# A change to a kernel

A Trainium2 kernel in raw Bass. Each change is traced through the code before it is run; then its result is given, and at the end why.

## The inputs

From the reference program:

~~~python
D_MODEL = 1024
BATCH = 1
SEQ = 512
DEPTH = 2
N_BRANCH = 4
MIX_W = D_MODEL // N_BRANCH
HEAD_DIM = 64
BLOCK = 128
A_HEADS = MIX_W // HEAD_DIM
A_KV = A_HEADS // 2
WINDOW = 128
B_HEADS = MIX_W // HEAD_DIM
B_KV = B_HEADS // 2
ROPE_THETA = 10000.0
GRID_W = 64
C_VDIM = HEAD_DIM
C_DIM = C_VDIM // 2
C_HEADS = MIX_W // C_VDIM
C_KV = C_HEADS // 2
D_HEADS = 4
D_KDIM = MIX_W // D_HEADS
D_VDIM = MIX_W // D_HEADS
CHUNK = 64
N_META = 16
FRONT = (-N_META) % BLOCK
META_END = FRONT + N_META
N_BUCKETS = 32
MAX_DIST = 128
D_FF = -(-(8 * D_MODEL) // (3 * 256)) * 256
RMS_EPS = 1e-6
MASK_VALUE = -1e30
F_FLOOR = 1e-30
IN_TOTAL = sum(IN_WIDTHS)
DEPTH_2 = 1
D_MIX = D_MODEL
D_ATTN = D_MIX // 2
N_Q_HEADS = D_ATTN // HEAD_DIM
N_KV_HEADS = 2
Q_PER_KV = N_Q_HEADS // N_KV_HEADS
BLOCK_2 = WINDOW
D_SSM = D_MIX - D_ATTN
SSM_GROUP = 16
N_SSM_GROUPS = D_SSM // SSM_GROUP
STATE = 64
D_KV = N_KV_HEADS * HEAD_DIM
D_IN = D_ATTN + 2 * D_KV + D_SSM
N_MOD = 9
EPS = 1e-6
def setup_inputs(seed=0):
    out = dict(first_inputs(seed))
    for name, value in second_inputs(seed + 1).items():
        if name != "x":
            out[name + "_2"] = value
    return out
def setup_inputs(seed=0):
    import zlib
    import numpy as np
    out = dict(_drawn_inputs(seed))
    spreads = {}
    factors = {'attn_sink': 8.0,
     'qk_norm_q': 8.0,
     'qk_norm_k': 8.0,
     'g_pre_ff1_2': 5.242,
     'g_post_ff1_2': 7.494,
     'g_pre_mix_2': 3.354,
     'g_post_mix_2': 4.084,
     'attn_sinks_2': 16.856,
     'ssm_a_re_2': 64.0,
     'ssm_a_im_2': 30.728,
     'ssm_log_step_2': 38.936,
     'ssm_b_re_2': 41.84,
     'ssm_b_im_2': 46.504,
     'ssm_c_re_2': 45.928,
     'ssm_c_im_2': 42.96,
     'ssm_b_glu_2': 22.33,
     'g_attn_out_2': 5.579,
     'g_ssm_out_2': 6.019,
     'g_pre_ff2_2': 5.651,
     'g_post_ff2_2': 8.0}
    for name, (base, spread) in spreads.items():
        noise = np.random.default_rng([zlib.crc32(name.encode()), seed]).standard_normal(out[name].shape)
        drawn = base * np.exp(spread * noise) if base else spread * noise
        out[name] = __import__('jax').numpy.asarray(drawn.astype(out[name].dtype))
    for name, factor in factors.items():
        out[name] = (out[name] * factor).astype(out[name].dtype)
    return out
~~~

## The kernel

This version passes the check below. Parts that the changes do not touch are left out, as marked.

~~~python
from contextlib import ExitStack
import numpy as np
import concourse.bass as bass
from concourse import mybir
F32 = mybir.dt.float32
F32R = mybir.dt.float32r
ALU = mybir.AluOpType
ACT = mybir.ActivationFunctionType
AX = mybir.AxisListType.X
P = 128
D = 1024
KT = D // P
# ... lines 13 to 29 left out
NB = 3
# ... lines 31 to 35 left out
HALF = 64
# ... lines 37 to 69 left out
    row = np.where(pos < META, -1, (pos - META) // 64).astype(np.float32)
# ... lines 71 to 111 left out
def layout(v):
    v = {k: np.asarray(a) for k, a in v.items()}
    f32 = np.float32
    rows = lambda a: np.broadcast_to(a.reshape(1, -1), (P, a.size))
    cols = lambda a: a.reshape(-1, P).T
    consts, onehot, band, alibi = constants()
    def slots(w, cols=CG):
# ... lines 119 to 187 left out
    def __init__(self, n, terms, pieces, rows=P, loads=(), split=False):
        self.n, self.terms, self.pieces, self.rows, self.loads, self.split = n, terms, pieces, rows, loads, split
        self.buf, self.turn, self.bank = n % NB, n // NB, 0
class Load:
    def __init__(self, n, src, kts, cols=CG, s=None):
        self.n, self.src, self.kts, self.slot, self.turn, self.done = n, src, kts, n % NS, n // NS, None
        self.cols, self.s, self.raw, self.after = cols, s, None, None
# ... lines 195 to 198 left out
ENTRIES = [(k, META, L) for k in range(NFULL)] + [(k, a, z) for a, z in SPANS for k in range(NFULL, KT)]
# ... lines 200 to 204 left out
def build(nc, ins, out_dram):
    with ExitStack() as ctx:
# ... lines 207 to 209 left out
        def rounded(name, place=None):
            at, cols = places[place or name]
# ... lines 212 to 225 left out
        T = sb("temps", KT * L)
# ... lines 227 to 230 left out
        PS = ctx.enter_context(nc.psum_tensor("acc", [P, 8, 512], F32))
# ... lines 232 to 235 left out
        def part(t, names, name, rows=P):
# ... lines 237 to 390 left out
        S = {n: sem(n) for n in names}
        lin_full = [sem(f"lin_full{b}") for b in range(NB)]
# ... lines 393 to 396 left out
        jobs, loads, splits = [], [], []
# ... lines 398 to 407 left out
        def job(terms, pieces, rows=P, use=(), split=False):
# ... lines 409 to 481 left out
        def ffn(n, high_part, wp, wd, pieces, signal, ada=False, scaled=None, bias=None, halves=False, x=None, first=()):
# ... lines 483 to 487 left out
            for half in range(2):
                for i in range(FH * half, FH * half + FH):
# ... lines 490 to 495 left out
                    if ada and 2 <= i < 20:
                        ada_jobs.append(job(None, [(0, 2)]))
                        ada_jobs[-1].freed = mark("mod_ready")
                    pair[0].freed = mark("act_ready") if scaled is None else mark("gate_scaled")
                    pair[1].freed = mark("hidden_ready")
# ... lines 501 to 505 left out
                for i in range(KT):
                    ld = load(wd[half, i], FH, split=True, cols=P)
                    f["down"][half].append(split_job(ld, range(FH), 0, [(HIDH[:, k, :], HIDL[:, k, :]) for k in range(FH)],
                                                     pieces))
                    f["down"][half][-1].freed = mark(signal)
            f["ready"] = [j.freed for j in f["down"][1]]
            if f["first"]:
                f["first"][-1].bank = 1
# ... lines 514 to 517 left out
        for l in range(DEPTH):
# ... lines 519 to 525 left out
            for i, source in enumerate((FAQ, FAQ + 1, FCQ, FCQ + 1, FAK, FCK)):
                ly["w"].append(early(ins["w_fm"][l, source], KT, P))
                ly["fm"].append(split_job(ly["w"][-1], range(KT), 0, xu, FULL))
                if l == 0 and i == 2:
# ... lines 530 to 532 left out
                    for j in bias_jobs:
                        j.freed = mark("row_ready")
            for j in ly["fm"]:
                j.freed = mark("fm_ready")
            ly["tm"] = []
            for i in (0, 1, 5):
                lds = [early(ins["w_tm"][l, i, h], KT // 2, CG) for h in range(2)]
                ly["w"] += lds
                for t, (a, z) in enumerate(TILES[:NT - (l and i == 1)]):
                    j = job([(xh[:, a:z], xl[:, a:z], high(lds[k // 4])[:, k % 4, :], low(lds[k // 4])[:, k % 4, :])
                             for k, (xh, xl) in enumerate(xu)], [(0, CG)], rows=z - a, use=lds, split=True)
                    j.freed = mark("tm_ready")
# ... lines 545 to 553 left out
            for i in (3, 4, 2):
                lds = [load(ins["w_tm"][l, i, h], KT // 2, split=True, at=spare[i][h]) for h in range(2)]
                ly["w"] += lds
                for t in range(NT - (l and i == 3)):
                    fill(tokens=True, group=i, t=t, lds=lds)
            for i in (FDQ, FDQ + 1, FDG, FDG + 1):
                a = 1024 * (i - FDQ)
                ld = load(ins["w_fm"][l, i], KT, split=True, cols=P, at=toep_r[:, a:a + 1024])
# ... lines 562 to 569 left out
            ly["gw"] = [load(ins["w_gb"][l, n, k], KT + 2, split=True, cols=P) for n in range(4) for k in range(KT)]
# ... lines 571 to 575 left out
            for i in range(KT):
                ld = load(ins["w_out"][l, i], KT, split=True, cols=P)
                ly["out"].append(split_job(ld, range(KT), 0, tiles_of(ly["xm"], range(KT)), pieces))
            for j in ly["out"]:
                j.freed = mark("h_done")
            ly["norm_ffn"] = norm(H, [j.freed for j in ly["out"]], range(KT), pieces, None, total=fm_tile(3))
# ... lines 582 to 587 left out
        norm_final = norm(H, h_there, range(KT), TOKENS, "h_done", total=TMP, bank=7, inverse=RFINAL)
# ... lines 589 to 591 left out
        for i in range(6, 10):
            b2["u"] += fm_jobs([load(ins["w_in2"][i], KT, cols=P)], U, TOKENS, (0,))
        b2["u"][-1].bank = 1
        for j in b2["u"]:
            j.freed = mark("fm_ready")
        b2["qkv"] = [load(ins["w_in2"][i], KT, cols=P) for i in range(6)]
        for i, ld in enumerate(b2["qkv"]):
            ld.done = (S["proj_full"], i + 1)
        b2["glu"] = [load(ins["w_glu"][i], 4, cols=P) for i in range(4)]
        for i, ld in enumerate(b2["glu"]):
            ld.done = (S["proj_full"], 6 + i + 1)
        n_attn_ready, n_ssm_ready = [], [mark("ssm_ready") for _ in range(4)]
        b2["n_ssm"] = norm(SSM_Y, n_ssm_ready, range(4), TOKENS, bank=7, to=4)
        b2["n_attn"] = norm(Y, n_attn_ready, range(4), TOKENS, bank=7)
# ... lines 606 to 614 left out
        after_first = len(loads)
        b2["x2"] = [parts(each(U), each(UR), each(T8), n["done"], n["pieces"], bias=mod[:, 48:56]) for n in b2["mix"]["pre"]]
        b2["ffn2"] = ffn(None, T8, ins["w2_pair"], ins["w2_down"], TOKENS, "f_done", halves=True, x=b2["x2"][0], first=b2["first"])
        b2["next"] = loads[after_first:after_first + 2]
# ... lines 619 to 621 left out
        att, groups = [], []
        def attend(kind, l, t, i, mix, a, rows, cells, heads, sink=None):
            if i % 2 == 0:
                groups.append(dict(n=len(groups), mix=mix, a=a, z=a + rows, rows=rows))
            n, last = len(att), att[-1] if att else None
            att.append(dict(n=n, kind=kind, l=l, t=t, i=i % 2, rows=rows, cells=cells, heads=heads, sink=sink,
                            group=groups[-1], cell0=last["cell0"] + len(last["cells"]) if last else 0,
                            marked=kind in "BC", metas=kind != "W",
# ... lines 630 to 636 left out
        def layer_attention(l, kind):
            q, k, v = {"A": (AQ, AK, TAV), "B": (BQ, BK, TBV), "C": (CQ, CK, TCV)}[kind]
            for t, (a, z) in enumerate(TILES[:NT - l]):
# ... lines 640 to 644 left out
                for i in range(2):
                    cells, heads = [], []
                    for j in range(2):
# ... lines 648 to 650 left out
                        for comp in range(2 if kind == "C" else 1):
                            w = 32 if kind == "C" else 64
                            r = slice(64 * j + 32 * comp, 64 * j + 32 * comp + w)
# ... lines 654 to 669 left out
        for ly in layers:
            for kind in "CAB":
                first = len(att)
                layer_attention(ly["l"], kind)
                ly[kind] = (first, len(att))
                ly["groups"] = len(groups)
                if kind == "C":
                    ly["xy"][2]["ready"] = [(S["c_ready"], ly["l"] + 1)] * 2
                else:
                    ly["xy"]["ABC".index(kind)]["ready"] = [(S["y_ready"], len(groups))] * 2
        first2 = len(att)
        for t in range(4):
# ... lines 682 to 684 left out
            for i in range(4):
                cells, heads = [], []
                for j in range(2):
                    r, h = slice(64 * j, 64 * j + 64), i + 4 * j
# ... lines 689 to 692 left out
                attend("W", 0, t, i, 2 * (i // 2), c0, P, cells, heads, sink)
        att2 = (first2, len(att))
        n_attn_ready += [(S["y_ready"], len(groups) - 1)] * 2 + [(S["y_ready"], len(groups))] * 2
# ... lines 696 to 709 left out
        def cell_end(n):
            return att[n]["cell0"] + len(att[n]["cells"])
        def gates_before(f):
            l = int(f["n"] >= FILLS[1])
            return 4 * l + f["n"] - (FILLS[l + 1] - 4)
        def bank_of(c, g):
            return g if c["kind"] == "C" else 2 * (c["n"] % 2) + g
        alone_from = {ly["l"]: ly["B"][0] + 5 for ly in layers}
        def second_bank(n):
# ... lines 719 to 724 stand in the diff
            return 2 * n - (j == 0 and second_bank(n) == 7 and second_bank(n - 1) == 7)
        def bank_user(n):
            k = n - 1 if n and "C" in (att[n]["kind"], att[n - 1]["kind"]) else n - 2
            return cell_end(k) if k >= 0 else 0
        units = [(1, 3), (0, 4), (1, 2), (0, 0), (1, 1), (0, 1), (1, 0), (0, 2), (1, 4), (0, 3)]
# ... lines 730 to 734 left out
        def wait(eng, event):
            eng.wait_ge(event[0], event[1])
# ... lines 737 to 739 left out
        def acc(j, pieces=None):
            pieces = pieces or j.pieces
            return PB[j.buf][0:j.rows, j.bank:j.bank + len(pieces), 0:pieces[0][1] - pieces[0][0]]
# ... lines 743 to 764 left out
        def _(pool):
# ... lines 766 to 857 left out
            def residual_out(ready):
                for i in range(4):
                    wait(pool, ready[2 * i + 1])
# ... lines 861 to 903 left out
        def _(pe):
            mm, turn = nc.tensor.matmul, nc.tensor.transpose
            def split_lin(j, tiles=(), between=None):
                if j.n >= NB:
                    wait(pe, jobs[j.n - NB].freed)
                for ld in j.loads:
                    pe.wait_ge(S["w_low"], ld.s + 1)
                for s, (a, z) in enumerate(j.pieces):
                    for i, (wh, wl, xh, xl) in enumerate(j.terms):
                        if s == 0 and tiles:
                            wait(pe, tiles[i])
# ... lines 915 to 921 left out
            def staged_lin(js, x):
                for stage in range(3):
                    for j in js:
                        if stage == 0:
                            if j.n >= NB:
                                wait(pe, jobs[j.n - NB].freed)
                            pe.wait_ge(S["w_high"], j.loads[0].s + 1)
                        elif stage == 1:
                            pe.wait_ge(S["w_low"], j.loads[0].s + 1)
                        for s, (a, z) in enumerate(j.pieces):
                            for i, (wh, wl, xh, xl) in enumerate(j.terms):
                                if s == 0 and j is js[0] and stage != 1:
                                    wait(pe, x["is_low" if stage else "is_high"][i])
# ... lines 935 to 938 left out
            def half_lin(js, x, half, stages):
                for stage in stages:
                    for j in js:
                        a, z = j.pieces[0]
                        for i in range(4 * half, 4 * half + 4):
                            if j is b2["out"][0] and stage != 1:
                                wait(pe, x["is_low" if stage else "is_high"][i])
                            wh, wl, xh, xl = j.terms[i]
                            last = mm(PB[j.buf][:, 0, 0:z - a], (wh, wl, wh)[stage], (xh, xh, xl)[stage][:, a:z],
                                      start=half == 0 and stage == 0 and i == 0, stop=half == 1 and stage == 2 and i == KT - 1)
                        if half == 1 and stage == 2:
                            last.then_inc(lin_full[j.buf], 1)
            def out_front(js, x, n):
# ... lines 952 to 964 stand in the diff
                if i == 0 and n["n"]:
                    pe.wait_ge(S["mean_read"], n["n"])
                if i == 0 and n["total"] is not None:
                    x = n["total"]
                    pe.wait_ge(S["sq_used"], n["sq0"] + KT - 2)
# ... lines 970 to 972 left out
                    last = mm(n["acc"][:, s, :], mean[P * len(n["tiles"])], x[:, a:z],
                              start=i == 0, stop=i == len(n["tiles"]) - 1)
# ... lines 975 to 1000 left out
            def edge_lin(e, from_=0, tiles=()):
                def inside(i):
                    if i == KT:
                        post_mean(e, 0)
                    elif e["pre"]:
# ... lines 1006 to 1013 left out
            def first_lin(js, xs, e):
                for half, x in enumerate(xs):
                    a, z = x["pieces"][0]
                    for k in range(KT):
                        wait(pe, x["is_high"][k])
                        wait(pe, x["is_low"][k])
                        for j in js:
                            if half == 0 and k == 0:
                                if j.bank == 0:
                                    wait(pe, jobs[j.n - NB].freed)
                                pe.wait_ge(S["w_low"], j.loads[0].s + 1)
                            out, (wh, wl, xh, xl) = PB[j.buf][:, j.bank, a - META:z - META], j.terms[k]
# ... lines 1026 to 1034 left out
            def inputs_lin(js, e):
                for half, (a, z) in enumerate(SPANS):
                    for c, j in enumerate(js):
                        if half == 0:
                            if j.bank == 0:
                                wait(pe, jobs[j.n - NB].freed)
                            for ld in j.loads:
                                pe.wait_ge(w_ready[ld.slot], 16 * (ld.turn + 1))
                        for k, (w, x) in enumerate(j.terms):
                            if c == 0:
                                pe.wait_ge(S["u_shifted"], KT * half + k + 1)
                            last = mm(PB[j.buf][:, j.bank, a - META:z - META], w, x[:, a:z], start=k == 0, stop=k == KT - 1,
# ... lines 1047 to 1054 left out
            def ffn(f, ada=None, ssm=False):
                for half in range(2):
# ... lines 1057 to 1068 left out
                    ready = [u.freed for _, u in f["pairs"][FH * half:FH * half + FH]]
# ... lines 1070 to 1085 left out
            def modulation(i):
                pe.wait_ge(S["ada_summed"], i + 1)
                j = ada_jobs[i]
                wait(pe, jobs[j.n - NB].freed)
# ... lines 1090 to 1093 left out
            def scores(c):
# ... lines 1095 to 1097 left out
                if c["marked"]:
                    if n and att[n - 1]["metas0"]:
                        pe.wait_ge(S["att_ptm"], att[n - 1]["metas0"])
# ... lines 1101 to 1103 left out
                    a = c["group"]["a"]
# ... lines 1105 to 1116 left out
            def turn_probs(c, j):
# ... lines 1118 to 1124 left out
                bank = second_bank(n) if j else 4
                if bank == 7 and second_bank(n - 1) == 4:
                    pe.wait_ge(S["fill_read"], filled_by[0])
                    pe.wait_ge(S["b_heads_ready"], heads_by[0])
                if bank == 5 and second_bank(n - 1) == 4:
                    pe.wait_ge(S["ssm_y"], 4)
                of = lambda i: SB[0:rows, c["kept"] + (2 * i if c["kind"] == "C" else i), :]
                if j == 0 and c["metas"]:
                    if c["metas0"]:
                        pe.wait_ge(S["att_ptm"], c["metas0"])
                    seen = att[n + 1]["marked0"] + att[n + 1]["marked"] if n + 1 < len(att) else 0
                    if seen and n + 1 < made_scores[0]:
                        pe.wait_ge(S["att_meta"], seen)
                    elif c["marked0"] + c["marked"]:
                        pe.wait_ge(S["att_meta"], c["marked0"] + c["marked"])
                    for i in range(2):
                        turn(PS[0:META, 5, P * i:P * i + rows], of(i)[:, 0:META], ident[0:rows, 0:rows])
                for b, (col, v) in enumerate(c["heads"][j]):
                    if v.shape[0] == P:
# ... lines 1144 to 1163 stand in the diff
                k = len(c["heads"][0])
                for b in range(k):
# ... lines 1166 to 1172 stand in the diff
                a, z = TILES[t]
                pe.wait_ge(S["rope_ready"], NT * l + t + 1)
                if NT * l + t:
                    pe.wait_ge(S["b_heads_ready"], NT * l + t)
                pe.wait_ge(S["fill_read"], filled_by[0])
# ... lines 1178 to 1183 left out
            def fill_piece(f):
# ... lines 1185 to 1189 left out
                for ld in f["lds"]:
                    pe.wait_ge(S["w_low"], ld.s + 1)
# ... lines 1192 to 1218 left out
            def gated_step(s):
                if s in GLU_AT:
                    gate_products(GLU_AT.index(s))
                if s == MEAN_AT:
                    pe.wait_ge(S["proj_read"], 10)
                if MEAN_AT <= s < MEAN_AT + 4:
                    mean_tile(b2["n_ssm"], s - MEAN_AT)
            def attention(first, end, turns=None, l=0, gated=False):
                if gated:
                    scores(att[first])
                for n in range(first, end + 2):
                    if n < end and not gated:
                        if n == turns:
                            pe.wait_ge(S["b_heads_ready"], NT * (l + 1))
                        scores(att[n])
                        made_scores[0] = n + 1
                    if first <= n - 2:
                        values(att[n - 2])
                    if first <= n - 1 < end:
                        turn_probs(att[n - 1], 0)
                        if second_bank(n - 1) != 4:
                            turn_probs(att[n - 1], 1)
                    for f in fills_at.get(n, ()) if n < end else ():
                        fill_piece(f)
                    if gated:
                        if n + 1 < end:
                            scores(att[n + 1])
                        gated_step(n - first)
                    if first <= n - 1 < end and second_bank(n - 1) == 4:
                        turn_probs(att[n - 1], 1)
# ... lines 1249 to 1268 left out
            def gate_piece(ly, q):
# ... lines 1270 to 1272 left out
                def terms(out, first, xs, seen=()):
                    for m, (xh, xl) in enumerate(xs):
                        if seen:
                            wait(pe, seen[m])
# ... lines 1277 to 1281 left out
                pe.wait_ge(S["w_low"], ld.s + 1)
# ... lines 1283 to 1290 left out
            def linear_attention(ly):
                l = ly["l"]
                tiles = list(enumerate(TILES))
                pe.wait_ge(S["y_ready"], ly["groups"])
# ... lines 1295 to 1353 left out
                def outputs(n, hp, b, first):
# ... lines 1355 to 1362 left out
                    for i in range(2):
# ... lines 1364 to 1367 left out
                        if rows == P and b == (0 if d == 0 else HALF):
                            far = HALF - b
                            last = mm(PS[lo:lo + HALF, 4, P * hp + far:P * hp + far + w], v, AC[hp][b:b + w, i, :],
# ... lines 1371 to 1421 left out
            def bias_rows():
                pe.wait_ge(S["start_loaded"], 48)
                pe.wait_ge(S["params_loaded"], 16)
                for j in bias_jobs:
                    if j.n >= NB:
                        wait(pe, jobs[j.n - NB].freed)
# ... lines 1428 to 1430 left out
            def first_block():
                for ly in layers:
# ... lines 1433 to 1441 left out
                    wait(pe, ly["tm"][-1][2].freed)
# ... lines 1443 to 1452 left out
            def second_block():
# ... lines 1454 to 1456 left out
                wait(pe, b2["u"][-1].freed)
# ... lines 1458 to 1478 left out
            def state_space():
# ... lines 1480 to 1503 left out
                def outputs(q):
# ... lines 1505 to 1513 left out
                    for j in range(STEP):
                        for c in range(2):
                            for i in range(4):
                                n, r = 4 * q + i, slice(32 * i, 32 * i + 32)
# ... lines 1518 to 1539 left out
        def _(act):
            A = nc.scalar.activation
            def square(n, i):
# ... lines 1543 to 1547 left out
                wait(act, n["ready"][i])
                x = n["total"] if kept and i == 0 else SQ[i % 2]
                A(x[:, a:z], n["src"][:, n["tiles"][i], a:z], ACT.Square).then_inc(S["sq_ready"], 1)
            def root(n, rinv_used=None):
# ... lines 1552 to 1555 left out
                if rinv_used:
                    wait(act, rinv_used)
# ... lines 1558 to 1571 left out
            def empty(j, dst, name, func=ACT.Copy, **kw):
                full(act, j)
                return A(dst, acc(j), func, **kw).then_inc(S[name], 1)
            def high_weights(ld):
# ... lines 1576 to 1581 left out
                A(high(ld), slot(ld), ACT.Copy).then_inc(S["w_high"], 1)
            def advance(ld):
# ... lines 1584 to 1586 left out
                if ld.n + 2 < len(loads) and loads[ld.n + 2].s is not None:
                    high_weights(loads[ld.n + 2])
            def high_tile(p, k):
                if p["ready"]:
                    wait(act, p["ready"][k])
# ... lines 1592 to 1594 left out
                else:
                    A(xh, x, ACT.Copy, scale=p["scale"] if p["gain"] is None else p["gain"][:, k:k + 1]
# ... lines 1597 to 1600 left out
            def ssm_step(i):
# ... lines 1602 to 1611 left out
                if i in TURN_AT:
# ... lines 1613 to 1616 left out
                    for c in range(2):
                        A(STAGE[m % 2][:, 512 * c:512 * c + 512], PS[:, 6 + c, :], ACT.Copy).then_inc(S["bt_staged"], 1)
# ... lines 1619 to 1624 left out
            def edge_squares(e, more=(), front=None, stored=False, ahead=0):
                for i, (k, a, z) in enumerate(ENTRIES):
                    if ahead <= i < NFULL:
                        advance(e["lds"][i])
                    elif NFULL <= i < NFULL + 2:
# ... lines 1630 to 1633 left out
                    elif NFULL + 2 <= i < KT:
# ... lines 1635 to 1644 left out
                    wait(act, e["js"][i].freed)
# ... lines 1646 to 1655 left out
            def shifted(half, at):
                n, (a, z) = b2["ffn1"]["edge"]["pre"][half], SPANS[half]
                for k in at:
                    wait(act, n["done"][k])
                    x = U[:, k, a:z]
                    A(x, x, ACT.Identity, bias=mod[:, 24 + k:25 + k]).then_inc(S["u_shifted"], 1)
            def ffn(f, then=None, ssm=False):
                if f["scaled"]:
                    root(f["norm"])
                elif not f["first"]:
# ... lines 1666 to 1670 left out
                for half in range(2):
                    for i in range(FH * half, FH * half + FH):
                        g, u = f["pairs"][i]
                        if f["scaled"]:
                            gate = two(G[i % 2], f["pieces"])
                            wait(act, g.freed)
                            A(gate, gate, ACT.Silu).then_inc(S["silu_ready"], 1)
                        else:
                            if i >= 2:
                                wait(act, f["pairs"][i - 2][1].freed)
                            empty(g, two(G[i % 2], f["pieces"]), "act_ready", ACT.Silu)
                        advance(g.loads[0])
                        if ssm:
                            ssm_step(i)
                        advance(u.loads[0])
# ... lines 1686 to 1690 left out
                    for i, j in enumerate(f["down"][half]):
                        advance(j.loads[0])
# ... lines 1693 to 1704 left out
            def copy_turned(c, j):
                n, rows = c["n"], c["rows"]
                k = sum(v.shape[0] == P for _, v in c["heads"][j])
# ... lines 1708 to 1710 left out
                A(PT[j][:, 0:k, 0:rows], PS[:, second_bank(n) if j else 4, 0:P * k].rearrange("p (k c) -> p k c", k=k)[:, :, 0:rows], ACT.Copy
                  ).then_inc(S["att_pt"], 1)
                if j == 0 and c["metas"]:
                    A(PTM[:, :, 0:rows], PS[0:META, 5, 0:256].rearrange("p (i c) -> p i c", i=2)[:, :, 0:rows], ACT.Copy
                      ).then_inc(S["att_ptm"], 1)
            def copy_group(c):
# ... lines 1717 to 1723 stand in the diff
                act.wait_ge(S["rope_turned"], NT * l + t + 1)
                if first_head(l, t) == 0:
                    A(dst[:, :, a:z], PS[:, 7, 0:256].rearrange("p (b c) -> p b c", b=2)[:, :, 0:z - a], ACT.Copy,
                      scale=HD ** -0.5)
                if t == NT - 1:
                    for j in range(2):
                        A(MKB[64 * j:64 * j + 64, META * j:META * j + META], PS[64 * j:64 * j + 64, 7, 256:256 + META],
                          ACT.Copy)
                A(BK[:, a:z], PS[:, 7, 256:256 + z - a], ACT.Copy).then_inc(S["b_heads_ready"], 1)
            def copy_fill(f):
                act.wait_ge(S["fill_full"], f["n"] + 1)
                if f["tokens"]:
                    a, z = TILES[f["t"]]
                    c = CG * (f["group"] - 3)
                    dst = VD[0:z - a, f["t"], :] if f["group"] == 2 else TMt[0:z - a, f["t"], c:c + CG]
                    A(dst, PS[0:z - a, 7, 0:CG], ACT.Copy).then_inc(S["fill_read"], 1)
                    return
                a, z = f["cut"]
                if f["tile"] < FDG:
                    A(DQ[f["tile"] - FDQ][:, a:z], PS[:, 7, 0:z - a], ACT.Copy, scale=HD ** -0.5).then_inc(S["fill_read"], 1)
# ... lines 1744 to 1746 left out
            def gated_step(s):
                if s in GLU_AT:
                    i = GLU_AT.index(s)
                    act.wait_ge(S["proj_full"], 6 + i + 1)
                    if i == 0:
                        act.wait_ge(S["half_bias"], 1)
                    if i >= 2:
                        act.wait_ge(S["ssm_ready"], i - 1)
                    A(G[i % 2][:, META:L], PS[:, 7, :], ACT.Tanh, bias=halfbias[:, i:i + 1], scale=0.5
                      ).then_inc(S["proj_read"], 1)
# ... lines 1757 to 1768 left out
                    for k in range(2):
                        square(b2["n_attn"], k)
            def attention(first, end, ly=None, gated=False):
                for n in range(first, end + 2):
                    c = att[n] if n < end else None
                    b = att[n - 1] if first <= n - 1 < end else None
                    cells = len(c["cells"]) if c else 0
                    if cells:
                        exps(c, 0)
                    if cells == 4:
                        exps(c, 1)
                        exps(c, 2)
                    if cells and gated:
                        exps(c, cells - 1)
                    if b:
                        copy_turned(b, 0)
                    if n - 2 >= first and att[n - 2]["i"]:
                        copy_group(att[n - 2])
                    if cells and not gated:
                        exps(c, cells - 1)
                    for f in fills_at.get(n, ()) if n < end else ():
                        copy_fill(f)
                    if gated:
                        gated_step(n - first)
                    if b and not gated:
                        copy_turned(b, 1)
                    if c and c["sink"]:
                        exp_sinks(c)
                    if ly and 0 <= n - ly["turn_step"] < NT:
                        copy_heads(ly["l"], n - ly["turn_step"])
                    if gated:
                        normed_step(n - first)
                    for ld in splits_at.get(n, ()) if n < end else ():
                        high_weights(ld)
                    if ly and 0 <= n - ly["log_step"] < NT:
                        high_log(ly["l"], n - ly["log_step"])
# ... lines 1805 to 1807 left out
            def high_log(l, t):
# ... lines 1809 to 1811 left out
                A(LZH[0:n, t, 0:w], LZ[0:n, t, 0:w], ACT.Copy).then_inc(S["log_high"], 1)
            def gate_splits(ly, i):
# ... lines 1814 to 1817 left out
                elif i < 4:
                    high_tile(ly["xy"][0], i - 2)
            def gate(ly, q):
# ... lines 1821 to 1826 left out
                if q % 2 == 0 and q:
                    high_weights(loads[ld.n + 1])
# ... lines 1829 to 1831 left out
            def linear_attention(ly):
# ... lines 1833 to 1844 left out
                act.wait_ge(S["y_ready"], ly["groups"])
# ... lines 1846 to 1850 left out
                for n, (d, t) in enumerate(units_of[l]):
# ... lines 1852 to 1856 left out
                    A(KF[:, :, 0:rows], PS[:, 5, 256:512].rearrange("p (i t) -> p i t", i=2)[:, :, 0:rows], ACT.Copy
# ... lines 1858 to 1880 left out
            def bias_rows():
                for i, j in enumerate(bias_jobs):
                    full(act, j)
                    A(rowA[:, 389 * i:389 * i + 389], PS[0:8, 2 * j.buf, 0:389], ACT.Copy).then_inc(S["row_ready"], 1)
# ... lines 1885 to 1904 left out
            def first_block():
                for ly in layers:
# ... lines 1907 to 1917 left out
                    for i, j in enumerate(ly["fm"]):
                        source = (FAQ, FAQ + 1, FCQ, FCQ + 1, FAK, FCK)[i]
                        if source == FCK:
                            full(act, j)
                            act.wait_ge(S["marks_cleared"], 2)
                            for g in range(4):
                                r = slice(32 * g, 32 * g + 32)
                                A(MKC[r, META * g:META * g + META], acc(j)[r, 0, 0:META], ACT.Copy)
# ... lines 1926 to 1932 left out
                    for i, t, j in ly["tm"]:
                        full(act, j)
                        acc_t, c = PB[j.buf][0:j.rows, 0, 0:CG], CG * (i % 3)
                        if i < 2:
# ... lines 1937 to 1940 left out
                            if l == 0 and (i, t) in ((0, 2), (0, 3)):
                                act.wait_ge(S["consts_loaded"], 16)
                                m = sums_at[0] + (t - 2) * (sums_at[1] - sums_at[0]) // 2
                                w = slice(m, m + (sums_at[1] - sums_at[0]) // 2)
                                A(con_r[:, w], con[:, w], ACT.Copy).then_inc(S["sums_rounded"], 1)
                            continue
                        A(TMt[0:j.rows, t, TAV:TAV + CG], acc_t, ACT.Copy).then_inc(S["tm_ready"], 1)
# ... lines 1948 to 1954 left out
                    high_weights(ly["out"][1].loads[0])
                    root_table()
                    for i, j in enumerate(ly["out"]):
                        advance(j.loads[0])
# ... lines 1959 to 1967 left out
                def projected(i):
                    act.wait_ge(S["proj_full"], i + 1)
                    if i < 4:
                        ins_ = A(Q2[i][:, META:L], PS[:, 7, :], ACT.Copy, scale=HD ** -0.5)
                    elif i == 4:
                        ins_ = A(K2[:, META:L], PS[:, 7, :], ACT.Copy)
                    else:
                        ins_ = A(V2, PS[:, 7, :].rearrange("p (t c) -> p t c", t=4), ACT.Copy)
# ... lines 1976 to 1979 left out
                for i in range(4):
                    r = slice(32 * i, 32 * i + 32)
                    A(X[r, KD0:KD0 + 2048].rearrange("p (q j c) -> p q j c", q=4, j=STEP)[:, :, :, 32 * i:32 * i + 32],
                      PS[r, 6, :].rearrange("p (q j c) -> p q j c", q=4, j=STEP), ACT.Copy).then_inc(S["kd_ready"], 1)
# ... lines 1984 to 1990 left out
                attention(*att2, gated=True)
# ... lines 1992 to 2004 left out
        def _(dve):
# ... lines 2006 to 2045 left out
            def low_tile(p, k):
                wait(dve, p["is_high"][k])
# ... lines 2048 to 2062 left out
            def low_weights(ld):
                dve.wait_ge(S["w_high"], ld.s + 1)
                V.tensor_tensor(low(ld), slot(ld), high(ld), ALU.subtract).then_inc(S["w_low"], 1)
            def advance(ld):
                if ld.raw is None and ld.n + 2 < len(loads) and loads[ld.n + 2].s is not None:
                    low_weights(loads[ld.n + 2])
# ... lines 2069 to 2076 left out
            def edge_values(e, g, plus, more=(), front=None, ahead=0):
                def total(i):
                    if i in SUMMED:
                        _, a, z = ENTRIES[i]
# ... lines 2081 to 2084 left out
                for i, (k, a, z) in enumerate(ENTRIES):
# ... lines 2086 to 2094 left out
                    elif NFULL <= i < NFULL + 2:
                        low_weights(e["lds"][i + 2])
                    elif NFULL + 2 <= i < KT:
# ... lines 2098 to 2109 left out
            def ffn(f, then, ada=None, l=0, ssm=False, weighted=None, front=None):
# ... lines 2111 to 2113 left out
                for i, (g, u) in enumerate(f["pairs"]):
                    part_of = lambda x: two(x[:, i % FH, :], f["pieces"])
                    hidden = two(G[i % 2], f["pieces"])
                    if f["scaled"]:
# ... lines 2118 to 2120 left out
                        advance(g.loads[0])
# ... lines 2122 to 2126 left out
                    else:
                        wait(dve, g.freed)
                        advance(g.loads[0])
# ... lines 2130 to 2134 left out
                    advance(u.loads[0])
# ... lines 2136 to 2157 left out
                    for k, j in enumerate(f["down"][i // FH]):
# ... lines 2159 to 2167 left out
                        advance(j.loads[0])
# ... lines 2169 to 2223 left out
            def meta_scores(c):
                n, rows, k = c["n"], c["rows"], len(c["cells"])
                out = SB[0:rows, c["kept"]:c["kept"] + k, 0:META]
                if c["kind"] == "C":
                    a, i = c["group"]["a"], c["i"]
# ... lines 2229 to 2239 left out
            def ratios(c):
# ... lines 2241 to 2243 left out
                if n >= 4:
                    dve.wait_ge(S["att_spread"], att[n - 4]["group"]["n"] + 1)
# ... lines 2246 to 2272 left out
                dve.wait_ge(S["att_pv"], n)
                V.tensor_copy(PT[1][:, 0:k, :], PS[:, second_bank(n), 0:P * k].rearrange("p (k c) -> p k c", k=k)
                              ).then_inc(S["att_pt"], 1)
            def scaled(c):
                g, rows = c["group"], c["rows"]
# ... lines 2278 to 2284 stand in the diff
                    i = GLU_AT.index(s - 1)
                    gate = G[i % 2][:, META:L]
                    dve.wait_ge(S["proj_read"], 6 + i + 1)
                    link(V.tensor_scalar(gate, gate, 0.5, 0.5, ALU.mult, ALU.add))
                    V.tensor_tensor(SSM_Y[:, i, META:L], UF[i][:, META:L], gate, ALU.mult).then_inc(S["ssm_ready"], 1)
                if s - 1 in OUT_AT:
                    low_weights(b2["mix"]["lds"][OUT_AT.index(s - 1)])
                if s == NORMED_AT:
                    rinv(b2["n_ssm"])
                if NORMED_AT <= s < NORMED_AT + 4:
                    normed_tiles(b2["n_ssm"], pp("g_ssm"), U, [s - NORMED_AT])
            def attention(first, end, ly=None, gated=False):
                for n in range(first, end + 2):
                    c = att[n] if n < end else None
                    cells = len(c["cells"]) if c else 0
                    mixed = first <= n - 1 < end and att[n - 1]["kind"] == "C"
                    if mixed:
                        ratios(att[n - 1])
                        difference(att[n - 1])
# ... lines 2304 to 2312 left out
                    if first <= n - 1 < end and not mixed:
                        ratios(att[n - 1])
# ... lines 2315 to 2320 left out
                    if gated and first <= n - 1 < end:
                        copy_second(att[n - 1])
                    if first <= n - 2 and att[n - 2]["i"]:
                        scaled(att[n - 2])
# ... lines 2325 to 2331 left out
                    if gated:
                        gated_step(n - first)
# ... lines 2334 to 2367 left out
            def gate_splits(ly, i):
# ... lines 2369 to 2372 left out
                elif i < 4:
                    low_tile(ly["xy"][0], i - 2)
            def merge(ly, q):
# ... lines 2376 to 2392 left out
                if q % 2 == 0 and q:
                    low_weights(loads[ld.n + 1])
                if q == 20:
                    low_tiles(ly["xy"][2])
            def linear_attention(ly):
# ... lines 2398 to 2434 left out
                def finish_unit(n):
# ... lines 2436 to 2438 left out
                    for hp in range(2):
                        for i in range(2):
                            r = slice(64 * i, 64 * i + 64)
# ... lines 2442 to 2702 left out
            def state_space():
                wait(dve, b2["u"][-1].freed)
# ... lines 2705 to 2808 left out
        def _(sp):
# ... lines 2810 to 2828 left out
            for n, (a, z) in zip(b2["ffn2"]["edge"]["post"], SPANS):
                for i in range(4):
                    wait(sp, n["done"][2 * i + 1])
# ... lines 2832 to 2844 left out
~~~

## The check

Each version is built for the chip and then run in the instruction-level simulator with its race detector on. The run must end, and the outputs must be finite and agree with the reference within bounds. A version can fail by a data race, a semaphore race, a deadlock, NaN or inf, wrong values, a read of memory that it has not written, or a refusal by the build. The simulator fills memory that was never written with NaN and refuses most reads of bytes that still belong to an earlier tile.

## Change 1, to the kernel above

~~~diff
--- before.py
+++ after.py
@@ -719,6 +719,12 @@
             if att[n]["kind"] == "W":
                 return 5
             return 7 if att[n]["kind"] == "B" and n >= alone_from[att[n]["l"]] else 4
+        def home(c):
+            other = c["kind"] == "W" and (c["group"]["n"] - att[att2[0]]["group"]["n"]) % 2
+            return [(bank, slice(256, 512)) for bank in (0, 1)] if other else [(6, slice(256 * i, 256 * i + 256)) for i in range(2)]
+        def home_user(c):
+            first = att[att2[0]]["group"]["n"]
+            return c["group"]["n"] - int(c["kind"] == "W" and c["group"]["n"] > first)
         def turned_before(n, j):
             if second_bank(n) == 4:
                 return 2 * n + j
@@ -952,13 +958,14 @@
                 for k in range(2):
                     mean_tile(n, k)
                 for c, j in enumerate(js):
-                    if c:
+                    wait(pe, jobs[j.n - NB].freed)
+                    pe.wait_ge(S["w_low"], j.loads[0].s + 1)
+                    half_lin([j], x, 0, range(2) if c == 0 else range(3))
+                    if c == 0:
                         for k in range(2, 4):
                             mean_tile(n, k)
-                        pe.wait_ge(S["y_ready"], len(groups))
-                    wait(pe, jobs[j.n - NB].freed)
-                    pe.wait_ge(S["w_low"], j.loads[0].s + 1)
-                    half_lin([j], x, 0, range(3))
+                        half_lin([j], x, 0, range(2, 3))
+                pe.wait_ge(S["y_ready"], len(groups))
                 half_lin(js, x, 1, range(3))
             def mean_tile(n, i):
                 x = SQ[i % 2]
@@ -1144,20 +1151,20 @@
                         last = turn(PS[:, bank, P * b:P * b + rows], of(j)[:, col:col + P], ident[0:rows, 0:rows])
                 last.then_inc(S["att_turned"], 1)
             def values(c):
-                n, rows, g, i = c["n"], c["rows"], c["group"]["n"], c["i"]
-                if i and g:
+                n, rows, g, i = c["n"], c["rows"], home_user(c), c["i"]
+                (bank, cols), (far, _) = home(c)
+                at_y, at_r = cols.start, home(c)[1][1].start
+                if g:
                     pe.wait_ge(S["y_ready"], g)
                 if i:
                     pe.wait_ge(S["att_r"], n + 1)
                     for m in range(2):
                         for j in range(2):
                             at = 4 * ((n - 1 + m) % 4) + (2 * j if c["kind"] == "C" else j)
-                            last = mm(PS[64 * j:64 * j + 64, 6, 256 + P * m:256 + P * m + rows],
+                            last = mm(PS[64 * j:64 * j + 64, far, at_r + P * m:at_r + P * m + rows],
                                       rcp[0:rows, at:at + 1].to_broadcast([rows, HD]), ident[0:rows, 0:rows],
                                       start=True, stop=True, skip_group_check=True)
                     last.then_inc(S["att_spread"], 1)
-                elif g:
-                    pe.wait_ge(S["y_ready"], g)
                 pe.wait_ge(S["att_pt"], 2 * n + 2)
                 if c["metas"]:
                     pe.wait_ge(S["att_ptm"], c["metas0"] + 1)
@@ -1166,7 +1173,7 @@
                     for j in range(2):
                         v = c["heads"][j][b][1]
                         x = PT[j][:, b, 0:rows] if v.shape[0] == P else PTM[:, j, 0:rows]
-                        last = mm(PS[64 * j:64 * j + 64, 6, P * i:P * i + rows], v, x, start=b == 0, stop=b == k - 1,
+                        last = mm(PS[64 * j:64 * j + 64, bank, at_y + P * i:at_y + P * i + rows], v, x, start=b == 0, stop=b == k - 1,
                                   skip_group_check=True)
                 last.then_inc(S["att_pv"], 1)
             def turn_heads(l, t):
@@ -1717,7 +1724,8 @@
                 g, rows = c["group"], c["rows"]
                 act.wait_ge(S["att_pv"], c["n"] + 1)
                 A(Y[:, g["mix"]:g["mix"] + 2, g["a"]:g["z"]],
-                  PS[:, 6, 0:256].rearrange("p (i c) -> p i c", i=2)[:, :, 0:rows], ACT.Copy).then_inc(S["att_out"], 1)
+                  PS[:, home(c)[0][0], home(c)[0][1]].rearrange("p (i c) -> p i c", i=2)[:, :, 0:rows], ACT.Copy
+                  ).then_inc(S["att_out"], 1)
             def copy_heads(l, t):
                 dst = X[:, base + 10 * L:base + 12 * L].rearrange("p (b c) -> p b c", b=2)
                 a, z = TILES[t]
@@ -2278,7 +2286,8 @@
                 dve.wait_ge(S["att_spread"], g["n"] + 1)
                 dve.wait_ge(S["att_out"], g["n"] + 1)
                 y = Y[:, g["mix"]:g["mix"] + 2, g["a"]:g["z"]]
-                V.tensor_tensor(y, y, PS[:, 6, 256:512].rearrange("p (i c) -> p i c", i=2)[:, :, 0:rows], ALU.mult
+                spread = PS[:, home(c)[1][0], home(c)[1][1]]
+                V.tensor_tensor(y, y, spread.rearrange("p (i c) -> p i c", i=2)[:, :, 0:rows], ALU.mult
                                 ).then_inc(S["y_ready"], 1)
             def gated_step(s):
                 if s - 1 in GLU_AT:
~~~

### Trace

1. The diff, hunk by hunk.
 - Hunk 1 adds `home(c)`, a pair of (bank, columns) for the PV output and for the spread reciprocals. Normally this is bank 6, columns 0:256 and 256:512. For every second group of kind "W" it is banks 0 and 1, columns 256:512. `home_user(c)` gives the `y_ready` count to wait for.
 - Hunk 2 reorders `out_front`: job 0 runs stages 0 and 1, then mean tiles 2 and 3, then stage 2. The `y_ready` wait moves below the loop.
 - Hunks 3 and 4 make `values` write through `home` and wait on `home_user`.
 - Hunk 5 (`copy_group`, ScalarE) and hunk 6 (`scaled`, VectorE) read through `home`.

2. Numbers for the W run. `layer_attention` makes two entries per tile for three kinds. Whatever `NT` is, the total before `first2` is even, and each pair is one group. W adds 4 tiles × 4 entries = 16 entries in 8 groups. Counting from `first2`, call the entries e0..e15 and the groups g0..g7. Odd groups hold e2,e3, e6,e7, e10,e11 and e14,e15. `bank_of` returns `2 * (c["n"] % 2) + g`, so even entries score into banks 0 and 1, and odd entries into banks 2 and 3. The new home therefore shares banks 0 and 1 with the scores of even entries.

3. Are the `home_user` counts right for home reuse? Let G be the absolute number of g0. g0 waits for `y_ready` ≥ G, and g1 also for G. g2 waits for G+1, so g0 is scaled before bank 6 is reused. g3 waits for G+2, so g1 is scaled before banks 0 and 1 are reused. g7 waits for G+6, which covers g5. Non-W groups keep `g = group n`, with the same truth test. `scaled` increments in group order on VectorE, so between homes the counts close.

4. Do accumulations survive in the shared bank? The Trainium skill's PSUM page says a first matmul clears the written bits over the whole bank in the quadrants it touches. In `values`, spread goes to `far` = bank 1 as single start/stop matmuls, and PV goes to bank 0. Loop `b` starts and finishes each half without a score in between, since PE starts and completes matmuls in program order. e3 clearing the bits of e2's finished columns changes no data. Values are not harmed this way.

5. Could a score overwrite the home's bytes? The W cell construction and the column widths in `scores` are left out, so whether scores stay inside columns 0:256 is not shown. The placement at 256:512 presumes it. No finding rests on that.

6. Is PE's PV write into bank 0 ordered against ScalarE's read of the scores there? PE order with `gated`: iteration e3 runs `values(e1)`, both `turn_probs(e2)`, `scores(e4)` and `gated_step(3)`. Iteration e4 opens with `values(e2)`. `scores(e4)` fills banks 0 and 1. `values(e2)` then writes `PS[64*j:..., 0, 256:384]`.

7. The waits of `values(e2)` are fully printed: `y_ready` ≥ G; no `att_r`, since `i` is 0; `att_pt` ≥ 2n+2; no `att_ptm`, since `metas` is false for W. The two `att_pt` increments for e2 come from `copy_turned(e2, 0)` on ScalarE and `copy_second(e2)` on VectorE, both in their iteration e3.

8. ScalarE, iteration e3: `exps(e3)`, `copy_turned(e2, 0)`, `copy_group(e1)`, `gated_step(3)`, then sinks and norm steps. Only iteration e4 issues `exps(c, 0)` and `exps(c, cells - 1)` for e4, which read banks 0 and 1. So `copy_turned(e2, 0)` precedes `exps(e4)`, and the count that releases `values(e2)` says nothing about `exps(e4)`. In the other direction, `exps(e4)` needs `scores(e4)`, which PE issued before `values(e2)`.

9. Can another printed wait order the pair? `turn_probs(e4)`, which needs e4's exponentials, stands in PE iteration e5, after both `values(e2)` and `values(e3)`. The body of `exps` is left out, and the only printed `att_pv` waits are in `copy_group` and `copy_second`. `gated_step(3)` on PE waits only for its weights and for `proj_read`, not for the exponentials. Nothing shown orders them: PE writes bank 0, columns 256:384, while ScalarE may read bank 0 scores, on all four quadrants. The columns differ, but the PSUM page says two engines in one bank and quadrant at once collide even on disjoint columns, and that the hardware does not arbitrate.

10. The second entry of the group. `values(e3)` writes spread to bank 1 after `att_r` from `ratios(e3)`, which does not imply that `exps(e4, 1)` has finished reading bank 1. Its PV does wait for `att_pt` from `copy_turned(e3, 0)`, which ScalarE issues after `exps(e4)`. That part is ordered; the spread is not.

11. The reading side. In iteration e5 ScalarE runs `copy_turned(e4, 0)` and then `copy_group(e3)`, now reading bank 0, columns 256:512. PE, after `turn_probs(e4)`, issues `scores(e6)` into banks 0 and 1; `bank_user(e6)` gives the cell end of e4, an exponential count rather than `att_out` or `y_ready`. The score write and the copy read can meet in bank 0. `scaled(e3)` on VectorE reads bank 1 with the same exposure to `scores(e6)` and to `exps(e6)`. The same repeats for g3 and g5.

12. How did the kernel avoid this before? With everything in bank 6, `copy_group` waited `att_pv`, `scaled` waited `att_out`, and the next `values` waited `y_ready`, so the three engines took bank 6 in turn. Banks 0 to 3 were shared only by scores and exponentials. The new homes break that separation.

13. `out_front`. Job 1's first half now has no explicit `y_ready` wait, but it follows mean tiles 2 and 3, whose squares wait on `n["ready"]` = `y_ready` at `len(groups)`. `mean_tile`'s own wait for those squares is left out. Job 0's first stages run before that, and g7 lives in banks 0 and 1. If job 0 has `buf` 0 it would also hit g7, but its number is not visible. Stages still run 0, 1, 2 within each job, and `start` stays at half 0, stage 0, so accumulation holds. No circular wait appears.

14. Operands: ScalarE and VectorE read PSUM legally, `scaled` has a single PSUM input, and the slices are 256 wide, matching the rearrange. Nothing here for the build to refuse.

15. Weighing: counts, accumulation bits and shapes hold. The earliest fault is the unordered sharing of bank 0 between `values(e2)` and `exps(e4)`, followed by the bank 1 spread and by `copy_group(e3)` against `scores(e6)`. The forecast is a data race in the form of a PSUM bank conflict. Some doubt remains because the columns appear disjoint and the bodies of `scores` and `exps` are partly left out.

Verdict before the run: it fails with a data race (chance of passing: 22 in 100).

### Result

The version failed with a data race.

~~~text
PsumBankConflict: PSUM bank conflict (core 0): DVE READ(acc) and the earlier PE WRITE(acc) both use PSUM bank 0, partitions 0-31, and nothing orders them: the earlier instruction is PE instruction #16872 and engine DVE is only synchronized with PE instructions through #16867.
Prior Instruction I-20064 :  PE Matmult wait:S[att_pt]>=114 out=[dt.float32@acc_set+256:[[4096, 64], [1, 128]]] in=[dt.float32@mixed_set+3168:[[4224, 128], [1, 128]], dt.float32@work_set+4752:[[14784, 128], [1, 64]]] start_tensor_calc=True stop_tensor_calc=True tile_size=(128, 64) tile_position=(0, 0) 
Current Instruction I-32452 : DVE TENSOR_TENSOR_REDUCE_ADD_MIN wait:S[att_scores]>=117 out=[dt.float32@temps_set:[[4224, 128], [1, 256]], dt.float32@small_set+8:[[304, 128], [1, 1]]] in=[dt.float32@acc_set:[[4096, 128], [1, 256]], dt.float32@con_set+2576:[[4624, 128], [1, 256]], dt.float32@small_set+68:[[304, 128], [4, 1]], -1] isa_opcode=174 verify=True op_name=TENSOR_TENSOR_REDUCE_ADD_MIN rd1_en=True subdim=0 shape=CustomDveShape.TTSS imm2=0.0 row=1 perf_max=0 stateful=False 
~~~

## Trying a fix

Step 9's pair: PE #16872, waiting `att_pt` >= 114 = 2 * 56 + 2, is `values(e2)` in bank 0. The reader is DVE, waiting `att_scores` >= 117 and synchronized through #16867, likely on e4's scores, not `exps`. The home needs banks whose readers `values` already awaits: 4 and 5.

~~~diff
--- before.py
+++ after.py
@@ -722,5 +722,5 @@
         def home(c):
             other = c["kind"] == "W" and (c["group"]["n"] - att[att2[0]]["group"]["n"]) % 2
-            return [(bank, slice(256, 512)) for bank in (0, 1)] if other else [(6, slice(256 * i, 256 * i + 256)) for i in range(2)]
+            return [(bank, slice(256, 512)) for bank in (4, 5)] if other else [(6, slice(256 * i, 256 * i + 256)) for i in range(2)]
         def home_user(c):
             first = att[att2[0]]["group"]["n"]
@@ -960,4 +960,6 @@
                 for c, j in enumerate(js):
                     wait(pe, jobs[j.n - NB].freed)
+                    if j.buf == 2:
+                        pe.wait_ge(S["y_ready"], len(groups))
                     pe.wait_ge(S["w_low"], j.loads[0].s + 1)
                     half_lin([j], x, 0, range(2) if c == 0 else range(3))
@@ -1136,4 +1138,6 @@
                 if bank == 5 and second_bank(n - 1) == 4:
                     pe.wait_ge(S["ssm_y"], 4)
+                if c["kind"] == "W" and att[n - 2]["i"] and home(att[n - 2])[0][0] == 4:
+                    pe.wait_ge(S["y_ready" if j else "att_out"], att[n - 2]["group"]["n"] + 1)
                 of = lambda i: SB[0:rows, c["kept"] + (2 * i if c["kind"] == "C" else i), :]
                 if j == 0 and c["metas"]:
@@ -1157,4 +1161,5 @@
                 if g:
                     pe.wait_ge(S["y_ready"], g)
+                pe.wait_ge(S["att_pt"], 2 * n + 2)
                 if i:
                     pe.wait_ge(S["att_r"], n + 1)
@@ -1166,5 +1171,4 @@
                                       start=True, stop=True, skip_group_check=True)
                     last.then_inc(S["att_spread"], 1)
-                pe.wait_ge(S["att_pt"], 2 * n + 2)
                 if c["metas"]:
                     pe.wait_ge(S["att_ptm"], c["metas0"] + 1)
~~~

The moved `att_pt` wait clears both turned-bank readers before spread and PV. `copy_turned(e4, 0)` and `copy_second(e4)` precede `copy_group(e3)` and `scaled(e3)`; the new waits hold e5's turns until those reads end. The job in `buf` 2 waits for the last group. No wait appears circular. Risks are the left-out waits of `copy_second`, an unseen use of banks 4 and 5, and a hidden fault in `out_front`; passing is likelier than not. Chance of passing: 77 in 100.

The patched version passed the check.

The run confirms that homes in banks 4 and 5 pass the check; it was not run on a chip. The patch cures the fault and keeps the second home. The try's "already awaits" held only for the PV: in change 1 the spread stood before the `att_pt` wait, and the patch had to move that wait up. For each kind the spread now waits for `att_pt`, in bank 6 too, where that is more order than needed. The turn waits and the `buf` 2 wait were not tested alone, and `copy_second`'s turn wait is a guess at left-out lines.

## Why change 1 failed

The rule is bank × quadrant, from the skill's PSUM page: disjoint columns do not separate two engines. Before the change PV and spread had bank 6 to themselves in the printed attention code, and `att_pv`, `att_out` and `y_ready` passed it between engines.

By the skill page a chip could be harmed: a TensorE write that meets a VectorE read there at the same time raises `PSUM_COLLISION` and mostly gives the reader wrong data.

The trace in hindsight. Steps 6, 7 and 9 decided it on the writer's side: the waits of `values(e2)` cover no reader of e4's scores.

The reader was misnamed. Step 6, "ScalarE's read of the scores there", and step 8, "for e4, which read banks 0 and 1", rested on the left-out body of `exps`. The reported reader is a DVE reduce writing `temps_set`. Steps 9, 10, 11 and 15 build on the wrong name, and step 11's "an exponential count" names a semaphore whose wait is not printed. Step 12, "shared only by scores and exponentials", omits that DVE reader.

Step 10's unordered spread also rests on left-out lines. The step 11 pair was not reported; the patched version lacks it, since no home shares a bank with scores. Step 13's doubt about g7 in banks 0 and 1 is not settled by the runs: the patched version moves g7 to banks 4 and 5 and adds a `y_ready` wait for a job with `buf` 2.

To carry over. When a matmul output moves into spare columns of a PSUM bank that holds scores, list every access that another engine makes to that bank, VectorE reductions included, and check that each one in the same quadrants is ordered either before or after the new write, because disjoint columns of one bank and quadrant still collide.
